# A change to a kernel

A Trainium2 kernel in Tile. Each change is traced through the code before it is run; then its result is given, and at the end why.

## The inputs

From the reference program:

~~~python
D_MODEL = 1024
BATCH = 1
SEQ = 1024
DEPTH = 1
CHUNK = 64
MIX_W = D_MODEL
FOX_W = MIX_W // 2
LRU_W = MIX_W - FOX_W
FOX_HEADS = 8
FOX_HD = FOX_W // FOX_HEADS
LRU_BLOCKS = 8
LRU_BW = LRU_W // LRU_BLOCKS
LRU_C = 8.0
CONV_K = 4
D_FF = 4 * D_MODEL
Q_BLOCK = 128
LN_EPS = 1e-5
DN_ALPHA = (2.0 * DEPTH) ** 0.25
DN_BETA = (8.0 * DEPTH) ** -0.25
Q_OFF = 0
K_OFF = Q_OFF + FOX_W
V_OFF = K_OFF + FOX_W
LX_OFF = V_OFF + FOX_W
LG_OFF = LX_OFF + LRU_W
FG_OFF = LG_OFF + LRU_W
IN_COLS = FG_OFF + FOX_HEADS
kernel_name = "fox_rglru_macaron_deepnorm_block"
_drawn_inputs = setup_inputs
def setup_inputs(seed: int = 0) -> dict:
    key = jax.random.key(seed)
    ks = iter(jax.random.split(key, 32))
    f32 = jnp.float32
    def nrm(shape, scale):
        return jax.random.normal(next(ks), shape, f32) * scale
    d_in, d_ff = D_MODEL ** -0.5, D_FF ** -0.5
    x = jax.random.normal(next(ks), (BATCH, SEQ, D_MODEL), f32)
    w_in = nrm((DEPTH, D_MODEL, IN_COLS), d_in)
    w_in = w_in.at[:, :, V_OFF:V_OFF + FOX_W].multiply(DN_BETA)
    a0 = jax.random.uniform(next(ks), (DEPTH, LRU_W), f32, 0.9, 0.999)
    p = a0 ** (1.0 / LRU_C)
    lru_lambda = jnp.log(p) - jnp.log1p(-p)
    return {
        "x": x,
        "ffn1_w_gate": nrm((DEPTH, D_MODEL, D_FF), d_in),
        "ffn1_w_up": nrm((DEPTH, D_MODEL, D_FF), d_in),
        "ffn1_w_down": nrm((DEPTH, D_FF, D_MODEL), d_ff * DN_BETA),
        "ln1_g": 1.0 + nrm((DEPTH, D_MODEL), 0.02),
        "ln1_b": nrm((DEPTH, D_MODEL), 0.02),
        "w_in": w_in,
        "b_forget": 3.0 + nrm((DEPTH, FOX_HEADS), 0.1),
        "conv_w": nrm((DEPTH, CONV_K, LRU_W), CONV_K ** -0.5),
        "conv_b": nrm((DEPTH, LRU_W), 0.02),
        "rg_wa": nrm((DEPTH, LRU_BLOCKS, LRU_BW, LRU_BW), LRU_BW ** -0.5),
        "rg_ba": nrm((DEPTH, LRU_BLOCKS, LRU_BW), 0.02),
        "rg_wx": nrm((DEPTH, LRU_BLOCKS, LRU_BW, LRU_BW), LRU_BW ** -0.5),
        "rg_bx": nrm((DEPTH, LRU_BLOCKS, LRU_BW), 0.02),
        "lru_lambda": lru_lambda,
        "w_out": nrm((DEPTH, MIX_W, D_MODEL), (MIX_W ** -0.5) * DN_BETA),
        "ln2_g": 1.0 + nrm((DEPTH, D_MODEL), 0.02),
        "ln2_b": nrm((DEPTH, D_MODEL), 0.02),
        "ffn2_w_gate": nrm((DEPTH, D_MODEL, D_FF), d_in),
        "ffn2_w_up": nrm((DEPTH, D_MODEL, D_FF), d_in),
        "ffn2_w_down": nrm((DEPTH, D_FF, D_MODEL), d_ff * DN_BETA),
        "ln3_g": 1.0 + nrm((DEPTH, D_MODEL), 0.02),
        "ln3_b": nrm((DEPTH, D_MODEL), 0.02),
    }
def setup_inputs(seed=0):
    import zlib
    import numpy as np
    out = dict(_drawn_inputs(seed))
    spreads = {}
    factors = {'ln1_g': 2.671,
     'b_forget': 64.0,
     'rg_ba': 30.05,
     'rg_bx': 28.697,
     'ln2_g': 2.831,
     'ln2_b': 2.847,
     'ln3_g': 7.538,
     'ln3_b': 7.769}
    for name, (base, spread) in spreads.items():
        noise = np.random.default_rng([zlib.crc32(name.encode()), seed]).standard_normal(out[name].shape)
        drawn = base * np.exp(spread * noise) if base else spread * noise
        out[name] = __import__('jax').numpy.asarray(drawn.astype(out[name].dtype))
    for name, factor in factors.items():
        out[name] = (out[name] * factor).astype(out[name].dtype)
    return out
~~~

## The kernel

This version passes the check below. Parts that the changes do not touch are left out, as marked.

~~~python
import math
from contextlib import ExitStack, contextmanager
import concourse.bass as bass
import concourse.tile as tile
from concourse import mybir
from concourse._compat import with_exitstack
from concourse.masks import make_identity
F32 = mybir.dt.float32
F32R = mybir.dt.float32r
I32 = mybir.dt.int32
AF = mybir.ActivationFunctionType
ALU = mybir.AluOpType
PSUM = bass.MemoryType.PSUM
DRAM = bass.MemoryType.DRAM
P = 128
D = 1024
T = 1024
FF = 4096
KT = D // P
NT = T // P
H = 512
FOX = 512
HEADS = 8
Q_OFF, K_OFF, V_OFF, LX_OFF, LG_OFF, FG_OFF = 0, 512, 1024, 1536, 2048, 2560
ALPHA = 2.0 ** 0.25
EPS = 1e-5
VW = 256 + 2 * HEADS
PRODUCTS = {
    1: (4, ("11", "22", ALU.add), ((0, 0, 1), (1, 1, 1))),
    2: (5, ("11", None, None), ((1, 0, 1), (1, 1, -1))),
    3: (0, ("12", "22", ALU.subtract), ((0, 1, 1), (1, 1, 1))),
    4: (3, ("21", "11", ALU.subtract), ((0, 0, 1), (1, 0, 1))),
    5: (6, ("22", None, None), ((0, 0, -1), (0, 1, 1))),
    6: (1, ("11", "12", ALU.add), ((1, 1, 1),)),
    7: (2, ("21", "22", ALU.add), ((0, 0, 1),)),
}
GELU_C = math.sqrt(2.0 / math.pi)
LINE = 64
EDGE = 40
def f32(ap):
    return ap.bitcast(F32)
class Block:
    def __init__(self, ctx, tc):
        self.tc, self.nc, self.ctx = tc, tc.nc, ctx
        self.n = 0
        self.A, self.xT = {}, {}
        def pool(name, bufs=1, **kw):
            return ctx.enter_context(tc.tile_pool(name=name, bufs=bufs, **kw))
        self.edge = pool("edge", side="right")
        self.edge.tile([P, EDGE], F32, name="edge")
        self.const = pool("const")
        self.rawp = pool("rawp", 2)
        self.rowp = pool("rowp", NT)
        self.small = pool("small", 4)
        self.dram = pool("scr", 1, space=DRAM)
        nc = self.nc
        self.ident = self.const.tile([P, P], F32, name="ident")
        make_identity(nc, self.ident)
        self.eps = self.const.tile([P, 1], F32, name="eps")
        nc.vector.memset(self.eps, EPS)
    @contextmanager
    def pool(self, name, bufs=1, **kw):
        with self.tc.tile_pool(name=self.nm(name), bufs=bufs, reuse_waits="tile", **kw) as p:
            yield p
    @contextmanager
    def banks(self):
        with self.pool("bank", 6, space=PSUM) as ps, self.pool("sum", 2, space=PSUM) as xs:
            self.sum_bank = lambda: xs.tile([P, H], F32, tag="x", name=self.nm("x"))
            yield lambda: ps.tile([P, H], F32, tag="b", name=self.nm("b"))
    def fetch(self, dst, src):
        if self.fetched is None:
            self.fetched = self.nc.sync.dma_start(dst, src)
        else:
            with self.tc.issue_after(self.fetched.ins):
                self.fetched = self.nc.sync.dma_start(dst, src)
    def row(self):
        return self.rowp.tile([P, D], F32, tag="row", name=self.nm("row"))
    def open_acc(self, src, half):
        if half == 0:
            self.acc = [self.row() for _ in range(NT)]
        for i in range(4 * half, 4 * half + 4):
            self.fetch(self.acc[i], src[i * P:(i + 1) * P, :])
            self.scale_acc(i)
    def scale_acc(self, i):
        self.nc.scalar.activation(self.acc[i], self.acc[i], AF.Copy, scale=ALPHA)
    @contextmanager
    def psum(self):
        with self.pool("psS", 2, space=PSUM) as self.psS, self.pool("psA", 4, space=PSUM) as self.psA:
            yield
    def nm(self, s):
        self.n += 1
        return f"{s}_{self.n}"
    def s_tile(self):
        return self.psS.tile([P, 2, H], F32, tag="s", name=self.nm("s"))
    def s_banks(self):
        s = self.s_tile()
        return iter([s[:, 0, :], s[:, 1, :]]).__next__
    def a_tile(self):
        return self.psA.tile([P, H], F32, tag="a", name=self.nm("a"))
    def raw(self, shape):
        return self.rawp.tile(shape, F32, tag="raw", name=self.nm("raw"))
    def split(self, src, shape, pool, tag):
        nc = self.nc
        hi = pool.tile(shape, F32R, tag=tag, name=self.nm("hi"))
        lo = pool.tile(shape, F32R, tag=tag, name=self.nm("lo"))
        nc.scalar.copy(hi, src)
        nc.vector.tensor_tensor(lo, src, f32(hi), ALU.subtract)
        return hi, lo
    def split_ws(self, src, k):
        hi, lo = (self.wsp.tile([P, 4 * VW], F32R, tag="ws", name=self.nm("w"))[:, 0:D].rearrange("p (k c) -> p k c", k=k) for _ in range(2))
        self.nc.scalar.copy(hi, src)
        self.nc.vector.tensor_tensor(lo, src, f32(hi), ALU.subtract)
        return hi, lo
    def mm3(self, out, lhs, rhs, first, last, goes_on=False):
        mm = self.nc.tensor.matmul
        (ah, al), (bh, bl) = lhs, rhs
        mm(out, ah, bh, start=first, stop=False, skip_group_check=goes_on)
        mm(out, ah, bl, start=False, stop=False, skip_group_check=goes_on)
        return mm(out, al, bh, start=False, stop=last, skip_group_check=goes_on)
    def open_xT(self, pool, half):
        self.xT[half] = [[pool.tile([P, 4, H], F32R, tag=f"w{2 * n + l}", name=self.nm("xT")) for l in range(2)] for n in range(2)]
    def x_parts(self, half, k):
        return tuple(t[:, k % 4, :] for t in self.xT[half][k // 4])
    def to_xT(self, i, in_s):
        nc = self.nc
        cols = slice((i % 4) * P, (i % 4 + 1) * P)
        bank = self.s_banks() if in_s else self.a_tile
        for half in range(2):
            xh, xl = (t[:, :, cols] for t in self.xT[i // 4][half])
            pt = self.transposed(self.acc[i], half, bank)
            nc.scalar.copy(xh, pt)
            self.mark = nc.vector.tensor_tensor(xl, pt, f32(xh), ALU.subtract)
        self.scale_acc(i)
    def load_gb(self, g, b, gb):
        for t, v in zip(gb, (g, b)):
            self.fetch(t, bass.AP(tensor=v.tensor, offset=v.offset, ap=[[0, P], [1, D]]))
        self.nc.gpsimd.tensor_scalar(gb[0], gb[0], -1.0, 1.0, op0=ALU.mult, op1=ALU.mult)
        self.gb = gb
    def layer_norm(self, i):
        nc, v, gb = self.nc, self.nc.vector, self.gb
        a = self.acc[i]
        st = self.small.tile([P, 2, 6], F32, tag="st", name=self.nm("st"))
        for j in range(2):
            v.bn_stats(st[:, j, :], a[:, j * H:(j + 1) * H])
        s = self.small.tile([P, 8], F32, tag="ln", name=self.nm("ln"))
# ... lines 146 to 154 left out
    def project(self, out, w, half, wsl=slice(0, P)):
        for k in range(KT):
            self.mm3(out, (w[0][:, k, wsl], w[1][:, k, wsl]), self.x_parts(half, k), k == 0, k == KT - 1)
    def down_tile(self, i, f_tiles, scale, halves=(0, 1)):
        ts = slice(i * P, (i + 1) * P)
        for d in halves:
            ds = slice(d * H, (d + 1) * H)
            pa = self.a_tile()
            for n, (h, w) in enumerate(f_tiles):
                self.mm3(pa, tuple(v[:, ts] for v in h), tuple(v[:, ds] for v in w), n == 0, n == len(f_tiles) - 1)
            self.nc.vector.scalar_tensor_tensor(self.acc[i][:, ds], pa, scale, self.acc[i][:, ds], op0=ALU.mult, op1=ALU.add)
    def open_blocks(self, pool, names):
        for n in names:
            t = tuple(pool.tile([P, KT if n == "1" else 4, H], F32R, name=self.nm("A" + n)) for _ in range(2))
            if n == "1":
                self.A["11"] = tuple(v[:, 0:4, :] for v in t)
                self.A["12"] = tuple(v[:, 4:KT, :] for v in t)
            else:
                self.A[n] = t
    def transposed(self, rows, half, bank):
        pt = bank()
        for k in range(4):
            c = (4 * half + k) * P
            self.nc.tensor.transpose(pt[:, k * P:(k + 1) * P], rows[:, c:c + P], self.ident)
        return pt.rearrange("p (k t) -> p k t", t=P)
    def block_parts(self, name, j, src):
        hi, lo = (t[:, :, j * P:(j + 1) * P] for t in self.A[name])
        self.nc.scalar.copy(hi, src)
        self.nc.vector.tensor_tensor(lo, src, f32(hi), ALU.subtract)
    def block_1(self, j, half, rows, bank):
        self.block_parts(("11", "12")[half], j, self.transposed(rows, half, bank))
    def blocks_2(self, rows, bank, t21, s):
        nc, v = self.nc, self.nc.vector
        r1, r2 = rows[0:4], rows[4:NT]
        for j in range(4):
            nc.scalar.copy(t21[j], self.transposed(r2[j], 0, bank))
            a22 = self.transposed(r2[j], 1, bank)
            v.tensor_tensor(s[j], a22, t21[j], ALU.add)
            self.block_parts("s1", j, s[j])
            self.block_parts("22", j, a22)
        yield
        a11 = []
        for j in range(4):
            a11.append(self.transposed(r1[j], 0, bank))
            v.tensor_tensor(s[j], s[j], a11[j], ALU.subtract)
            self.block_parts("s2", j, s[j])
            yield
        for j in range(4):
            v.tensor_tensor(t21[j], a11[j], t21[j], ALU.subtract)
            self.block_parts("s3", j, t21[j])
            yield
        for j in range(4):
            a12 = self.transposed(r1[j], 1, bank)
            v.tensor_tensor(s[j], a12, s[j], ALU.subtract)
            self.block_parts("s4", j, s[j])
            yield
    def gu_views(self, *ws):
        return [w.rearrange("(k p) f -> p k f", p=P) for w in ws]
    def first_raws(self, *ws):
        raws = [self.raw([P, KT, 2 * P]) for _ in ws]
        def load(half):
            ks = slice(4 * half, 4 * half + 4)
            for r, w in zip(raws, self.gu_views(*ws)):
                self.nc.sync.dma_start(r[:, ks, :], w[:, ks, 0:2 * P])
        return raws, load
    def gate_up(self, wg, wu, h_d, rows, bank, tp, wsp, raws, later=(), aside=None):
        nc, v = self.nc, self.nc.vector
        A = self.A
        def block(dt=F32):
            return wsp.tile([P, 4, P], dt, tag="ws", name=self.nm("ws"))
        def two_blocks():
            return block(F32R), block(F32R)
        def parts(src, to=None):
            hi, lo = to or two_blocks()
            nc.scalar.copy(hi, src)
            v.tensor_tensor(lo, src, f32(hi), ALU.subtract)
            return hi, lo
        def less(x, y):
            t = tp.tile([P, 4, P], F32, tag="t", name=self.nm("t"))
            v.tensor_tensor(t, x, y, ALU.subtract)
            return t
        def quarters(r):
            return r[:, 0:4, 0:P], r[:, 0:4, P:], r[:, 4:KT, 0:P], r[:, 4:KT, P:]
        def weights(pair, view, w):
# ... lines 239 to 242 left out
            w["21"] = parts(b21)
            t1 = less(b12, b11)
            t2 = less(b22, t1)
            w["t2"] = parts(t2)
            w["t1"] = parts(t1)
            w["t3"] = parts(less(b22, b12))
            w["22"] = parts(b22)
            w["t4"] = parts(less(b21, t2))
        def first_pair(gate, up):
            both = gate, up
            b = [quarters(r) for r in raws]
            homes = {n: [two_blocks() for _ in both] for n in ("11", "21")}
            t21, s = ([block() for _ in range(4)] for _ in range(2))
            blocks = self.blocks_2(rows, bank, t21, s)
            t = {}
            def fill(m, n, src):
                k = both.index(m)
                m.w[n] = parts(src, homes[n][k] if n in homes else None)
            for m, q in zip(both, b):
                fill(m, "11", q[0])
            gate.one()
            up.one()
            for m, q in zip(both, b):
                t["1", m] = less(q[1], q[0])
                fill(m, "t1", t["1", m])
            if later:
                with self.tc.issue_after(up.mark.ins):
                    later[0]()
            for m, q in zip(both, b):
                fill(m, "21", q[2])
            if later:
                gate.two()
                up.two()
            for m, q in zip(both, b):
                t["2", m] = less(q[3], t["1", m])
            next(blocks)
            if later:
                later[1]()
            else:
                gate.two()
                up.two()
            for m in both:
                m.five()
                next(blocks)
                next(blocks)
            for m, q in zip(both, b):
                fill(m, "t4", less(q[2], t["2", m]))
                m.four_alone()
                if m is gate:
                    for _ in range(4):
                        next(blocks)
            for m in both:
                fill(m, "t2", t["2", m])
                m.six_five()
                next(blocks)
                next(blocks)
            for m, q in zip(both, b):
                fill(m, "t3", less(q[3], q[1]))
                m.seven_four()
            for m, q in zip(both, b):
                fill(m, "22", q[3])
                m.three_alone()
        class Matrix:
            def __init__(m, rows, s1, u, s5):
                m.w, m.s1, m.u, m.s5 = {}, s1, u, s5
                m.c = [r[:, k * H:(k + 1) * H] for k in range(2) for r in rows]
            def product(m, n, a, x=None):
                new = x is None
                if new:
                    x = bank()
                for k in range(4):
                    self.mm3(x, tuple(t[:, k, :] for t in m.w[n]), tuple(t[:, k, :] for t in A[a]), new and k == 0, k == 3, not new)
                return x
            def one(m):
                m.sum = self.sum_bank()
                for k in range(4):
                    m.mark = self.mm3(m.sum, tuple(t[:, k, :] for t in m.w["11"]), tuple(t[:, k, :] for t in A["11"]), k == 0, k == 3)
                nc.scalar.copy(m.s1, m.sum)
            def two(m):
                v.tensor_tensor(m.c[0], m.product("21", "12"), m.s1, ALU.add)
            def six(m):
                nc.scalar.copy(m.u, m.product("t2", "s2", m.sum))
            def five(m):
                m.z = m.product("t1", "s1")
                nc.scalar.copy(m.s5, m.z)
            def seven(m):
                v.tensor_tensor(m.c[3], m.product("t3", "s3", m.sum), m.s5, ALU.add)
            def three(m):
                v.tensor_tensor(m.c[1], m.product("22", "s4", m.z), m.u, ALU.add)
            def four(m):
                nc.scalar.copy(m.c[2], m.product("t4", "22", m.sum))
            def four_alone(m):
                nc.scalar.copy(m.c[2], m.product("t4", "22"))
            def six_five(m):
                m.six()
                v.tensor_tensor(m.c[1], m.u, m.s5, ALU.add)
            def seven_four(m):
                m.seven()
                v.tensor_tensor(m.c[2], m.c[2], m.sum, ALU.add)
            def three_alone(m):
                v.tensor_tensor(m.c[1], m.product("22", "s4"), m.c[1], ALU.add)
        def silu(g):
            for t in g:
                nc.scalar.activation(t, t, AF.Silu)
        def halves(r):
            return r[:, 0:H], r[:, H:]
        pending = None
        for pair in range(FF // P // 2):
            if pair == 0:
                g0, h0, first, fifth, uu, g1, h1, u = (self.row() for _ in range(8))
                homes = list(zip(halves(first), halves(uu), halves(fifth)))
                gate, up = Matrix((g0, g1), *homes[0]), Matrix((h0, h1), *homes[1])
            else:
                g0, g1, uu, h0, h1, u = (self.row() for _ in range(6))
                gate, up = (Matrix(r, r[1][:, 0:H], x, r[0][:, H:]) for r, x in zip(((g0, g1), (h0, h1)), halves(uu)))
            def finish(pair=pair, g=(g0, g1), h=(h0, h1), u=u):
                for x, y in zip(h, g):
                    v.tensor_tensor(x, x, y, ALU.mult)
                (a11, a21), (a12, a22) = (halves(x) for x in h)
                s5 = g[0][:, 0:H]
                v.tensor_tensor(u[:, 0:H], a11, a22, ALU.add)
                v.tensor_tensor(u[:, H:], a21, a22, ALU.add)
                v.tensor_tensor(s5, a11, a12, ALU.add)
                v.tensor_tensor(a21, a21, a11, ALU.subtract)
                v.tensor_tensor(a12, a12, a22, ALU.subtract)
                d = h_d[pair // 4][:, pair % 4].rearrange("r p t -> p r t")
                for n, t in enumerate((*h, u)):
                    nc.gpsimd.dma_start(d[:, 2 * n:2 * n + 2], t.rearrange("p (r t) -> p r t", r=2))
                return nc.gpsimd.dma_start(d[:, 6], s5)
            def end(pair=pair, finish=finish):
                store = finish()
                if aside is not None and pair == 2:
                    with self.tc.issue_after(store.ins):
                        aside()
            if pair == 0:
                first_pair(gate, up)
                silu((g0, g1))
                end()
                continue
            for m, view in zip((gate, up), self.gu_views(wg, wu)):
                weights(pair, view, m.w)
            for m in (gate, up):
                m.one()
                if pending:
                    pending()
                for step in ("two", "six", "five", "seven", "three"):
                    getattr(m, step)()
                def pending(m=m, gate=gate, g=(g0, g1), end=end, last=pair == FF // P // 2 - 1):
                    m.four()
                    if m is gate:
                        silu(g)
                    elif not last:
                        end()
        pending()
        return finish
    def down_ffn(self, wd, h_d, ln, order, vp, wp, finish, src, hooks, tail, after=None):
        nc, v = self.nc, self.nc.vector
        NQ, last = FF // P // 8, len(order) - 1
        wd_v = wd.rearrange("(q two p) d -> two p q d", two=2, p=P)
        with self.pool("dn_gb") as gp, self.pool("dn_b") as bp, self.pool("dn_t", 2) as tp:
            places = {"11": bp, "22": vp, "21": wp, "12": wp}
            blocks, raws, banks = {}, {}, {}
            self.fetched = None
            def load(slot):
                if slot >= NQ * len(order):
                    return
                n, q = divmod(slot, NQ)
                idx, (b, c, _), _ = PRODUCTS[order[n]]
                raws[slot] = self.raw([P, 4, H])
                self.fetch(raws[slot], h_d[q][idx].rearrange("f p t -> p f t"))
                for name in (b, c):
                    if name and (name, q) not in blocks:
                        t = blocks[name, q] = places[name].tile([P, 4, H], F32, tag=f"w{q}", name=self.nm("wd"))
                        j = int(name[1]) - 1
                        self.fetch(t, wd_v[int(name[0]) - 1][:, 4 * q:4 * q + 4, j * H:(j + 1) * H])
            def parts(src, home):
                if home:
                    t = home[0].tile([P, 4, H], F32R, tag=home[1], name=self.nm("ws"))
                    hi, lo = t[:, 0:2, :], t[:, 2:4, :]
                else:
                    hi, lo = (self.wsp.tile([P, 4 * VW], F32R, tag="ws", name=self.nm("ws"))[:, 0:2 * H]
                              .rearrange("p (k c) -> p k c", k=2) for _ in range(2))
                nc.scalar.copy(hi, src)
                self.mark = v.tensor_tensor(lo, src, f32(hi), ALU.subtract)
                return [(hi[:, k, :], lo[:, k, :]) for k in range(2)]
            def operands(n, f):
                q, j = divmod(f, 4)
                k = (f - 4 * NQ + tail) // 2 if n == last else -1
                homes = [(p, f"w{k}") if 0 <= k < 4 else None for p in (vp, wp)]
                b, c, op = PRODUCTS[order[n]][1]
                x = parts(raws[NQ * n + q][:, j:j + 2, :], homes[0])
                y = blocks[b, q][:, j:j + 2, :]
                if c:
                    t = tp.tile([P, 2, H], F32, tag="t", name=self.nm("t"))
                    v.tensor_tensor(t, y, blocks[c, q][:, j:j + 2, :], op)
                    y = t
                return list(zip(x, parts(y, homes[1])))
            def product(n, f, t, x, y):
                self.mm3(banks[n][t], tuple(p[:, t * P:(t + 1) * P] for p in x), y, f == 0, f == 4 * NQ - 1)
            def add(n, t, m, j, sign):
                a = self.acc[4 * m + t][:, j * H:(j + 1) * H]
                v.scalar_tensor_tensor(a, banks[n][t], 0.5 * sign, a, op0=ALU.mult, op1=ALU.add)
            def adds(n, t):
                return [lambda c=c: add(n, t, *c) for c in PRODUCTS[order[n]][2]]
            def norm(i):
                self.layer_norm(i)
            def rest():
                with self.tc.issue_after(self.mark.ins):
                    finish()
            def open_gb():
                self.load_gb(*ln, [gp.tile([P, D], F32, name=self.nm("gb")) for _ in range(2)])
            tasks = {(0, 3): [rest], (1, 0): [lambda: self.open_acc(src, 0)], (2, 0): [lambda: self.open_acc(src, 1)], (3, 8): [open_gb]}
            for n in range(last):
                for t in range(4):
                    tasks[n + 1, (9 if n < 2 else 2) + t] = adds(n, t)
            for (n, f), g in hooks(norm).items():
                tasks.setdefault((n, f), []).extend(g)
            for slot in range(2):
                load(slot)
            for n in range(len(order)):
                if n % 2 == 0:
                    banks[n] = [self.a_tile() for _ in range(4)]
                else:
                    s = [self.s_tile() for _ in range(2)]
                    banks[n] = [s[t // 2][:, t % 2, :] for t in range(4)]
                held = []
                for f in range(4 * NQ):
                    if f % 2 == 0:
                        two = operands(n, f)
                    held.append((f, *two[f % 2]))
                    if n < last or f < 4 * NQ - tail:
                        for t in range(4):
                            product(n, f, t, *held[-1][1:])
                        held = []
                    for g in tasks.get((n, f), []):
# ... lines 478 to 490 left out
    def log1p_exp_neg_abs(self, pool, x, shape):
        nc = self.nc
        e, z, z2, s = (pool.tile(shape, F32, name=self.nm("lp")) for _ in range(4))
# ... lines 494 to 505 left out
    def mixer_consts(self, conv_w, conv_b, wa, ba, wx, bx, lam, b_forget, w_in):
        nc, c = self.nc, self.const
        self.cw = c.tile([P, 4, 4], F32, name="cw")
        for k in range(4):
            nc.gpsimd.dma_start(self.cw[:, :, k], conv_w[k].rearrange("(c p) -> p c", p=P))
        vecs = []
        for nme, v in (("cb", conv_b), ("hba", ba.rearrange("b j -> (b j)")), ("hbx", bx.rearrange("b j -> (b j)")), ("lam", lam)):
            t = c.tile([P, 4], F32, name=nme)
            nc.gpsimd.dma_start(t, v.rearrange("(c p) -> p c", p=P))
            vecs.append(t)
        self.cb, self.hba, self.hbx, lam_t = vecs
        for t in (self.hba, self.hbx):
            nc.vector.tensor_scalar(t, t, 0.5, None, op0=ALU.mult)
        self.sp2 = c.tile([P, 4], F32, name="sp2")
        self.spm4 = c.tile([P, 4], F32, name="spm4")
        l1p = self.log1p_exp_neg_abs(c, lam_t, [P, 4])
        nc.vector.tensor_scalar(lam_t, lam_t, -1.0, 0.0, op0=ALU.mult, op1=ALU.max)
        nc.vector.tensor_tensor(l1p, l1p, lam_t, ALU.add)
        nc.vector.tensor_scalar(self.sp2, l1p, 2.0, None, op0=ALU.mult)
        nc.vector.tensor_scalar(self.spm4, l1p, -4.0, None, op0=ALU.mult)
        self.gate_src = [w.rearrange("(c two) i j -> two c i j", two=2) for w in (wa, wx)]
        self.gate_raw = c.tile([P, 2, P], F32, name="gate_raw")
        nc.gpsimd.memset(self.gate_raw, 0.0)
        self.bf = c.tile([P, HEADS], F32, name="bf")
        nc.gpsimd.dma_start(self.bf, bass.AP(tensor=b_forget.tensor, offset=b_forget.offset, ap=[[0, P], [1, HEADS]]))
        wr = c.tile([P, KT, HEADS], F32, name="wfr")
        nc.gpsimd.dma_start(wr, w_in.rearrange("(k p) f -> p k f", p=P)[:, :, FG_OFF:FG_OFF + HEADS])
        self.fgz = c.tile([P, HEADS, NT], F32, name="fgz")
        self.wf = wr
        self.tri = c.tile([P, P], F32, name="tri")
        self.ones = c.tile([P, P], F32, name="ones")
        nc.gpsimd.memset(self.ones, 1.0)
        nc.gpsimd.affine_select(self.tri, self.ones, pattern=[[1, P]], compare_op=ALU.is_ge, fill=0.0, base=0, channel_multiplier=-1)
    def gate_w(self, c, tp):
        raw = self.gate_raw
        for n, src in enumerate(self.gate_src):
            for b in range(2):
                self.nc.gpsimd.dma_start(raw[b * 64:(b + 1) * 64, n, b * 64:(b + 1) * 64], src[b, c])
        return self.split(raw, [P, 2, P], tp, "gw")
    def lru(self, c, half, s, tp, mix, state, between):
        nc, v = self.nc, self.nc.vector
        def tmp(tag, shape=(P, H), dt=F32):
            return tp.tile(list(shape), dt, tag=tag, name=self.nm(tag))
        zx = tp.tile([P, H + LINE], F32, tag="zx", name=self.nm("zx"))[:, 0:H + 3]
# ... lines 550 to 554 left out
        if half == 0:
            state["z"] = self.small.tile([P, 3], F32, tag="zc", name=self.nm("zc"))
# ... lines 557 to 590 left out
        if half == 0:
            state["h"] = self.small.tile([P, 1], F32, tag="hc", name=self.nm("hc"))
# ... lines 593 to 597 left out
    def forget(self):
# ... lines 599 to 615 left out
        self.cum_d = self.dram.tile([HEADS, T], F32, name="cum_d")
        nc.sync.dma_start(self.cum_d.rearrange("h (i t) -> (h i) t", t=P), ct)
    def columns(self, w_in, *offs):
        r = self.raw([P, 2, KT, P])
        for n, off in enumerate(offs):
            self.nc.sync.dma_start(r[:, n], w_in.rearrange("(k p) f -> p k f", p=P)[:, :, off:off + P])
        return [self.split_ws(r[:, n], KT) for n in range(2)]
    def mixer_in(self, w_in, lw, qw, later):
        nc = self.nc
        wv = w_in.rearrange("(k p) f -> p k f", p=P)
        self.q_d, self.k_d = (self.dram.tile([HEADS // 2, 2, P, T], F32, name=f"{n}_d") for n in "qk")
        self.v_d = self.dram.tile([HEADS, T, P], F32, name="v_d")
        self.mix_lru = []
        with self.tc.tile_pool(name="lru_t", bufs=1, reuse_waits="tile") as tp, \
                self.tc.tile_pool(name="lru_g", bufs=4, reuse_waits="tile") as gp, \
                self.tc.tile_pool(name="ev", bufs=3, reuse_waits="tile") as ev:
            def lru_half(c, half):
                s = self.s_tile()
                self.project(s[:, 0, :], lw[0], half)
                self.project(s[:, 1, :], lw[1], half)
                for g in later[:2]:
                    g()
                self.lru(c, half, s, tp, mix, state, lambda: qk_half(c, half))
            def qk_half(c, half):
# ... lines 640 to 646 left out
                for n, (scale, dst) in enumerate(zip((-0.125, 1.0), (self.q_d, self.k_d))):
                    hl = [ev.tile([P, H], F32R, tag="ev", name=self.nm("ev")) for _ in range(2)]
# ... lines 649 to 652 left out
            def v_tile(i):
# ... lines 654 to 666 left out
                hl = ev.tile([P, 4, 2, 64], F32R, tag="ev", name=self.nm("evv"))
# ... lines 668 to 674 left out
            for c in range(4):
                mix = tuple(self.hp.tile([P, T], F32R, tag="h", name=self.nm("mix")) for _ in range(2))
# ... lines 677 to 693 left out
                for g in range(2):
                    ks = slice(4 * g, 4 * g + 4)
                    hi, lo = (self.wsp.tile([P, 4, VW], F32R, tag="ws", name=self.nm("wv")) for _ in range(2))
# ... lines 697 to 707 left out
    def out_w(self, w_out, row0):
        wv = w_out.rearrange("(f p) d -> p f d", p=P)
        for c in range(2):
            r = self.raw([P, 2, D])
            f0 = row0 // P + 2 * c
            self.nc.sync.dma_start(r, wv[:, f0:f0 + 2, :])
            for j in range(2):
                yield tuple(t[:, 0, :] for t in self.split_ws(r[:, j:j + 1, :], 1))
    def attention(self, w_out, mixp, ln, normed):
# ... lines 717 to 719 left out
        with self.pool("att_p", 3) as pp, self.pool("att_t", 1) as tp, self.pool("att_pt", 6) as ptp, self.pool("att_qk", 2, side="right") as qkp:
            def load(h):
                cum = qkp.tile([P, T], F32, tag="cum", name=self.nm("cum"))
                q, kh, kl = (qkp.tile([P, T], F32R, tag=t, name=self.nm(t)) for t in ("q", "kh", "kl"))
                vt = qkp.tile([P, NT, P], F32R, tag="v", name=self.nm("v"))
# ... lines 725 to 734 left out
            def probs(h, i):
# ... lines 736 to 745 left out
                p = pp.tile([P, T], F32, tag="p", name=self.nm("p"))
                nc.gpsimd.affine_select(cum[:, ts], cum[:, ts], pattern=[[-1, P]], compare_op=ALU.is_ge, fill=1e30, base=0, channel_multiplier=1)
                m = self.small.tile([P, 4], F32, tag="m", name=self.nm("m"))
# ... lines 749 to 753 left out
            def to_pT(h, i, p):
                if i % 2:
                    pts[h, i // 2] = [tuple(ptp.tile([P, 4, 256], F32R, tag="pt", name=self.nm("pt")) for _ in range(2))
# ... lines 757 to 789 left out
            mix_d = [self.dram.tile([2, P, T], F32, name=f"mix{c}_d") for c in range(3)]
# ... lines 791 to 794 left out
            MIXES = 46, 48, 52
            fill = [(i, d) for i in range(NT) for d in range(2)]
            AHEAD = 3
            heads[0] = load(0)
            def out_tile():
                i, d = tiles.pop(0)
                self.down_tile(i, list(zip(mix + [mixes[3]], w_fox)), 1.0, (d,))
                if d:
                    self.layer_norm(i)
                    normed(i)
            for n in range(len(units) + AHEAD + 1):
                if n < len(units):
# ... lines 807 to 809 left out
                    if i == NT - 1:
                        if h % 2 == 0:
                            outs[h // 2] = tp.tile([P, T], F32, tag="o", name=self.nm("o"))
                        else:
                            mixes[h // 2] = tuple(mixp.tile([P, T], F32R, tag="h", name=self.nm("mix")) for _ in range(2))
# ... lines 815 to 817 left out
                if 0 <= n - AHEAD - 1 < len(units):
                    h, i = units[n - AHEAD - 1]
                    if i % 2 == 0:
                        values(h, i // 2)
                        if h == HEADS - 1:
                            tiles += [(i + 1, 0), (i + 1, 1), (i, 0), (i, 1)]
                if fill and (n < 2 or n % 8 in (2, 3, 4)):
                    i, d = fill.pop(0)
                    self.down_tile(i, lru_tiles, 1.0, (d,))
                if 45 <= n < 53 and n % 2:
                    w_fox.append(next(w_steps))
                if n in MIXES:
                    mix.append(tuple(self.hp.tile([P, T], F32R, tag="h", name=self.nm("mix")) for _ in range(2)))
                    for l in range(2):
                        nc.sync.dma_start(f32(mix[-1][l]), mix_d[len(mix) - 1][l])
                    if len(mix) == 3:
                        self.load_gb(*ln, [self.hp.tile([P, T], F32, tag="h", name=self.nm("gb")) for _ in range(2)])
# ... lines 835 to 838 left out
def kernel_body(
    ctx: ExitStack,
    tc: tile.TileContext,
    x, ffn1_w_gate, ffn1_w_up, ffn1_w_down, ln1_g, ln1_b, w_in, b_forget, conv_w, conv_b,
    rg_wa, rg_ba, rg_wx, rg_bx, lru_lambda, w_out, ln2_g, ln2_b,
    ffn2_w_gate, ffn2_w_up, ffn2_w_down, ln3_g, ln3_b,
    out,
):
    nc = tc.nc
    blk = Block(ctx, tc)
    xf = x[0]
    h_d = [[blk.dram.tile([7, 4, P, H], F32, name=f"h{n}{q}_d") for q in range(4)] for n in range(2)]
    x2_d = blk.dram.tile([T, D], F32, name="x2_d")
    REST = ("s1", "s2", "s4", "s3")
    with blk.pool("xl", side="right") as xl, blk.pool("x1") as x1, blk.pool("gu_t", 4) as tp, blk.pool("x22") as x22, \
            blk.pool("gu_ws", 16) as wsp, blk.banks() as bank, ExitStack() as inner:
        blk.open_blocks(x1, ("1",))
        blk.open_blocks(x22, ("22",))
        blk.open_blocks(xl, ("s3", "s1", "s2"))
        rows = [blk.row() for _ in range(4)]
        x2 = inner.enter_context(ExitStack())
        xp = x2.enter_context(blk.pool("x2", 4, side="right"))
        rows += [xp.tile([P, D], F32, tag="x2", name=blk.nm("x2")) for _ in range(4)]
        def open_s4():
            x2.close()
            blk.open_blocks(inner.enter_context(blk.pool("s4", side="right")), ("s4",))
        raws, load = blk.first_raws(ffn1_w_gate[0], ffn1_w_up[0])
        warm = bank()
        for _ in range(12):
            nc.tensor.transpose(warm[:, 0:P], blk.ident, blk.ident)
        for half in range(2):
            for i in range(4):
                nc.sync.dma_start(rows[i][:, half * H:(half + 1) * H], xf[i * P:(i + 1) * P, half * H:(half + 1) * H])
            load(half)
        for i in range(4, NT):
            nc.sync.dma_start(rows[i], xf[i * P:(i + 1) * P, :])
        def block_1(half):
            for j in range(4):
                blk.block_1(j, half, rows[j], bank)
        block_1(0)
        finish = blk.gate_up(ffn1_w_gate[0], ffn1_w_up[0], h_d[0], rows, bank, tp, wsp, raws, (lambda: block_1(1), open_s4), lambda: blk.mixer_consts(
            conv_w[0], conv_b[0], rg_wa[0], rg_ba[0], rg_wx[0], rg_bx[0], lru_lambda[0], b_forget[0], w_in[0]))
    with blk.psum():
        left = ExitStack()
        blk.wsp = left.enter_context(blk.pool("mx_ws", 8))
        with blk.pool("dn_v", side="right") as vp, blk.pool("dn_w", side="right") as wp:
            first = []
            def hooks(norm):
                def xT(i, in_s):
                    return lambda: blk.to_xT(i, in_s)
                def lru_columns():
                    first.append(blk.columns(w_in[0], LX_OFF, LG_OFF))
                n = [lambda i=i: norm(i) for i in range(4)]
                return {
                    (5, 0): [lambda: blk.open_xT(vp, 0)], (5, 7): [n[0]], (5, 11): [n[1], xT(0, False)], (5, 15): [xT(1, False)],
                    (6, 3): [n[2]], (6, 7): [n[3], xT(2, True)], (6, 11): [xT(3, True)], (6, 13): [lru_columns],
                }
            blk.down_ffn(ffn1_w_down[0], h_d[0], (ln1_g[0], ln1_b[0]), (5, 1, 4, 7, 3, 6, 2), vp, wp, finish, xf, hooks, 0)
            blk.open_xT(wp, 1)
            first.append(blk.columns(w_in[0], Q_OFF, K_OFF))
            blk.hp = left.enter_context(blk.pool("mx", 8))
            blk.mixer_in(w_in[0], *first, [lambda i=i: blk.to_xT(i, False) for i in range(4, NT)])
        mp = left.enter_context(blk.pool("mxp", 2))
        blk.fetched = None
        tiles, out_tile = blk.attention(w_out[0], mp, (ln2_g[0], ln2_b[0]),
                      lambda i: nc.gpsimd.dma_start(x2_d[(i + 4) % NT * P:((i + 4) % NT + 1) * P, :], blk.acc[i]))
        rows = blk.acc[4:] + blk.acc[:4]
        right = ExitStack()
        xr = right.enter_context(blk.pool("xr", side="right"))
        wsp = right.enter_context(blk.pool("gu_ws", 16, side="right"))
        blk.open_blocks(xr, ("22", "1"))
        for j in range(4):
            bank = blk.s_banks()
            for half in range(2):
                blk.block_1(j, half, rows[j], bank)
            if tiles:
                out_tile()
        while tiles:
            out_tile()
        left.close()
    with blk.pool("xl") as xl, blk.pool("gu_t", 4) as tp, blk.banks() as bank:
        blk.open_blocks(xl, REST)
        raws, load = blk.first_raws(ffn2_w_gate[0], ffn2_w_up[0])
        load(0)
        load(1)
        finish = blk.gate_up(ffn2_w_gate[0], ffn2_w_up[0], h_d[1], rows, bank, tp, wsp, raws)
    right.close()
    with blk.psum(), blk.pool("dn_ws", 10) as blk.wsp, blk.pool("dn_v", side="right") as vp, blk.pool("dn_w", side="right") as wp:
        def store(i):
            t = (i + 4) % NT
            nc.sync.dma_start(out[0, t * P:(t + 1) * P, :], blk.acc[i])
        def hooks(norm):
            n = [lambda i=i: (norm(i), store(i)) for i in range(4)]
            return {(5, 7): [n[0]], (5, 13): [n[1]], (7, 0): [n[2]], (7, 1): [n[3]]}
        blk.down_ffn(ffn2_w_down[0], h_d[1], (ln3_g[0], ln3_b[0]), (5, 1, 4, 7, 3, 6, 2), vp, wp, finish, x2_d, hooks, 10, store)
_INS = ['x', 'ffn1_w_gate', 'ffn1_w_up', 'ffn1_w_down', 'ln1_g', 'ln1_b', 'w_in', 'b_forget', 'conv_w', 'conv_b',
        'rg_wa', 'rg_ba', 'rg_wx', 'rg_bx', 'lru_lambda', 'w_out', 'ln2_g', 'ln2_b',
        'ffn2_w_gate', 'ffn2_w_up', 'ffn2_w_down', 'ln3_g', 'ln3_b']
_OUTS = [((1, T, D), 'float32')]
def kernel(**inputs):
    import numpy as _np
    import concourse.bacc as _bacc
    import concourse.tile as _tile
    from concourse import mybir as _mybir
    from concourse.bass_utils import run_bass_kernel_spmd as _run
    nc = _bacc.Bacc("TRN2", target_bir_lowering=False, num_devices=1)
    arrays, args = {}, []
    for name in _INS:
        a = _np.ascontiguousarray(inputs[name])
        arrays[f"in_{name}_dram"] = a
        args.append(nc.dram_tensor(f"in_{name}_dram", a.shape, _mybir.dt.from_np(a.dtype), kind="ExternalInput").ap())
    for i, (shape, dtype) in enumerate(_OUTS):
        dt = _mybir.dt.from_np(_np.dtype(dtype))
        args.append(nc.dram_tensor(f"out_{i}_dram", shape, dt, kind="ExternalOutput").ap())
    with _tile.TileContext(nc) as tc:
        kernel_body(tc, *args)
    r = _run(nc, [arrays], core_ids=[0])
    return r.results[0]["out_0_dram"]
~~~

## The check

Each version is built for the chip and then run in the instruction-level simulator with its race detector on. The run must end, and the outputs must be finite and agree with the reference within bounds. A version can fail by a data race, a semaphore race, a deadlock, NaN or inf, wrong values, a read of memory that it has not written, or a refusal by the build. The simulator fills memory that was never written with NaN and refuses most reads of bytes that still belong to an earlier tile. Tile gives a tile its slot at its first write; tiles of one tag take their slots in the order in which the code first writes them, while other ready work may be reordered; a deadlock over slots is found when the kernel is built.

## Change 1, to the kernel above

~~~diff
--- before.py
+++ after.py
@@ -1,5 +1,5 @@
 import math
-from contextlib import ExitStack, contextmanager
+from contextlib import ExitStack, contextmanager, nullcontext
 import concourse.bass as bass
 import concourse.tile as tile
 from concourse import mybir
@@ -36,6 +36,7 @@
 }
 GELU_C = math.sqrt(2.0 / math.pi)
 LINE = 64
+ENGINES = {mybir.EngineType.PE, mybir.EngineType.DVE, mybir.EngineType.Activation}
 EDGE = 40
 def f32(ap):
     return ap.bitcast(F32)
@@ -186,13 +187,15 @@
     def blocks_2(self, rows, bank, t21, s):
         nc, v = self.nc, self.nc.vector
         r1, r2 = rows[0:4], rows[4:NT]
+        a22 = []
         for j in range(4):
             nc.scalar.copy(t21[j], self.transposed(r2[j], 0, bank))
-            a22 = self.transposed(r2[j], 1, bank)
-            v.tensor_tensor(s[j], a22, t21[j], ALU.add)
+            a22.append(self.transposed(r2[j], 1, bank))
+            v.tensor_tensor(s[j], a22[j], t21[j], ALU.add)
             self.block_parts("s1", j, s[j])
-            self.block_parts("22", j, a22)
-        yield
+            for k in ((0,), (1,), (), (2, 3))[j]:
+                self.block_parts("22", k, a22[k])
+            yield
         a11 = []
         for j in range(4):
             a11.append(self.transposed(r1[j], 0, bank))
@@ -258,58 +261,68 @@
             def fill(m, n, src):
                 k = both.index(m)
                 m.w[n] = parts(src, homes[n][k] if n in homes else None)
+            def steps(n):
+                for _ in range(n):
+                    next(blocks)
+            if later:
+                later[0](0)
             for m, q in zip(both, b):
                 fill(m, "11", q[0])
             gate.one()
+            for m, q in zip(both, b):
+                t["1", m] = less(q[1], q[0])
+            if later:
+                later[0](1)
             up.one()
             for m, q in zip(both, b):
-                t["1", m] = less(q[1], q[0])
                 fill(m, "t1", t["1", m])
-            if later:
-                with self.tc.issue_after(up.mark.ins):
-                    later[0]()
+                fill(m, "21", q[2])
             for m, q in zip(both, b):
-                fill(m, "21", q[2])
+                t["2", m] = less(q[3], t["1", m])
             if later:
                 gate.two()
+                steps(1)
                 up.two()
-            for m, q in zip(both, b):
-                t["2", m] = less(q[3], t["1", m])
-            next(blocks)
-            if later:
+                steps(3)
                 later[1]()
             else:
+                steps(4)
                 gate.two()
                 up.two()
-            for m in both:
-                m.five()
-                next(blocks)
-                next(blocks)
-            for m, q in zip(both, b):
-                fill(m, "t4", less(q[2], t["2", m]))
-                m.four_alone()
-                if m is gate:
-                    for _ in range(4):
-                        next(blocks)
-            for m in both:
-                fill(m, "t2", t["2", m])
-                m.six_five()
-                next(blocks)
-                next(blocks)
-            for m, q in zip(both, b):
-                fill(m, "t3", less(q[3], q[1]))
-                m.seven_four()
+            x = bank()
+            steps(2)
+            gate.five(x)
+            fill(gate, "t4", less(b[0][2], t["2", gate]))
+            x = bank()
+            steps(2)
+            up.five(x)
+            fill(up, "t4", less(b[1][2], t["2", up]))
+            gate.four_alone()
+            steps(2)
+            fill(gate, "t2", t["2", gate])
+            up.four_alone()
+            steps(2)
+            gate.six_five()
+            fill(up, "t2", t["2", up])
+            homes["22"] = [two_blocks() for _ in both]
+            fill(gate, "t3", less(b[0][3], b[0][1]))
+            up.six_five()
+            steps(2)
+            fill(up, "t3", less(b[1][3], b[1][1]))
+            gate.seven_four()
+            steps(2)
+            up.seven_four()
             for m, q in zip(both, b):
                 fill(m, "22", q[3])
+            for m in both:
                 m.three_alone()
         class Matrix:
             def __init__(m, rows, s1, u, s5):
                 m.w, m.s1, m.u, m.s5 = {}, s1, u, s5
                 m.c = [r[:, k * H:(k + 1) * H] for k in range(2) for r in rows]
-            def product(m, n, a, x=None):
-                new = x is None
-                if new:
-                    x = bank()
+            def product(m, n, a, x=None, new=False):
+                if x is None:
+                    x, new = bank(), True
                 for k in range(4):
                     self.mm3(x, tuple(t[:, k, :] for t in m.w[n]), tuple(t[:, k, :] for t in A[a]), new and k == 0, k == 3, not new)
                 return x
@@ -322,8 +335,8 @@
                 v.tensor_tensor(m.c[0], m.product("21", "12"), m.s1, ALU.add)
             def six(m):
                 nc.scalar.copy(m.u, m.product("t2", "s2", m.sum))
-            def five(m):
-                m.z = m.product("t1", "s1")
+            def five(m, x=None):
+                m.z = m.product("t1", "s1", x, x is not None)
                 nc.scalar.copy(m.s5, m.z)
             def seven(m):
                 v.tensor_tensor(m.c[3], m.product("t3", "s3", m.sum), m.s5, ALU.add)
@@ -335,12 +348,12 @@
                 nc.scalar.copy(m.c[2], m.product("t4", "22"))
             def six_five(m):
                 m.six()
-                v.tensor_tensor(m.c[1], m.u, m.s5, ALU.add)
+                v.tensor_tensor(m.u, m.u, m.s5, ALU.add)
             def seven_four(m):
                 m.seven()
                 v.tensor_tensor(m.c[2], m.c[2], m.sum, ALU.add)
             def three_alone(m):
-                v.tensor_tensor(m.c[1], m.product("22", "s4"), m.c[1], ALU.add)
+                v.tensor_tensor(m.c[1], m.product("22", "s4"), m.u, ALU.add)
         def silu(g):
             for t in g:
                 nc.scalar.activation(t, t, AF.Silu)
@@ -349,8 +362,8 @@
         pending = None
         for pair in range(FF // P // 2):
             if pair == 0:
-                g0, h0, first, fifth, uu, g1, h1, u = (self.row() for _ in range(8))
-                homes = list(zip(halves(first), halves(uu), halves(fifth)))
+                g0, h0, first, fifth, g1, h1, u = (self.row() for _ in range(7))
+                homes = list(zip(halves(first), halves(first), halves(fifth)))
                 gate, up = Matrix((g0, g1), *homes[0]), Matrix((h0, h1), *homes[1])
             else:
                 g0, g1, uu, h0, h1, u = (self.row() for _ in range(6))
@@ -375,7 +388,8 @@
                     with self.tc.issue_after(store.ins):
                         aside()
             if pair == 0:
-                first_pair(gate, up)
+                with self.tc.manual_schedule(engines=ENGINES) if later else nullcontext():
+                    first_pair(gate, up)
                 silu((g0, g1))
                 end()
                 continue
@@ -875,8 +889,7 @@
         def block_1(half):
             for j in range(4):
                 blk.block_1(j, half, rows[j], bank)
-        block_1(0)
-        finish = blk.gate_up(ffn1_w_gate[0], ffn1_w_up[0], h_d[0], rows, bank, tp, wsp, raws, (lambda: block_1(1), open_s4), lambda: blk.mixer_consts(
+        finish = blk.gate_up(ffn1_w_gate[0], ffn1_w_up[0], h_d[0], rows, bank, tp, wsp, raws, (block_1, open_s4), lambda: blk.mixer_consts(
             conv_w[0], conv_b[0], rg_wa[0], rg_ba[0], rg_wx[0], rg_bx[0], lru_lambda[0], b_forget[0], w_in[0]))
     with blk.psum():
         left = ExitStack()
~~~

### Trace

1. The diff, hunk by hunk.
 - Import `nullcontext`; new constant `ENGINES` of PE, DVE and Activation.
 - `blocks_2`: `a22` becomes a list, "22" parts are written in the order 0, 1, none, (2, 3), and the first loop yields four times instead of once (bank tag "b", ws tiles `t21`, `s`).
 - `first_pair`: new order of fills, products and steps; `block_1` is called inside it; homes for "22"; `issue_after` is gone.
 - `product` and `five` accept a ready bank `x`.
 - `six_five` writes its sum to `m.u`; `three_alone` adds `m.u`.
 - Pair 0 takes 7 rows instead of 8; `s1` and `u` are the same half of `first`.
 - `first_pair` runs under `manual_schedule` in FFN 1 only.
 - The body passes `block_1` itself and no longer calls `block_1(0)` first.

2. Generator count. `blocks_2` now yields 4 (s1/22) + 4 (s2) + 4 (s3) + 4 (s4) = 16 times. The caller in FFN 1 makes 1+3, then 2, 2, 2, 2, 2, 2 = 16. In FFN 2 it makes 4 and then the same 12 = 16. No StopIteration arises, and the last yield stands after `block_parts("s4", 3, ...)`, so all of s4 is written.

3. Are all columns of "22" written? `((0,), (1,), (), (2, 3))[j]`: j=0 writes block 0, j=1 block 1, j=2 none, j=3 blocks 2 and 3. At j=3 `a22[2]` and `a22[3]` both exist. Complete after four steps.

4. Does each product read finished operands, in code order?
 - `one` reads "11": `later[0](0)` has filled A11 and `fill(m, "11")` the weights.
 - `two` reads "12": `later[0](1)` precedes it. In FFN 2 both halves were made by the body loop over `blk.block_1`.
 - `five` reads s1: four steps done, then two more.
 - `four_alone` reads A22 and t4: gate's t4 is filled before `gate.four_alone()`, up's likewise.
 - `gate.six_five` reads s2: 12 steps are done, and s2 was complete at 8.
 - `gate.seven_four` comes after 14 steps and reads s3, complete at 12.
 - `three_alone` comes after 16 and reads s4.
 The weight indices also agree: b[0] is gate and b[1] is up; t4 is q2 − t2 and t3 is q3 − q1, as before.

5. Arithmetic of `c[1]`. Before: u + s5, then + product 3. Now `v.tensor_tensor(m.u, m.u, m.s5)` and `c[1]` = product 3 + `m.u`. The sum is unchanged. `seven` still reads `m.s5`, which nobody overwrites, and `m.sum` still collects one, six, seven. `c[2]` = product 4 plus the final sum, unchanged.

6. `s1` and `u` share a half. For gate both are `first[:, 0:H]`. `s1` is written in `one`, read in `two`, and `u` is written in `six`, after `two`. Could six's copy overtake the read? Tile tracks a write after a read on the tile, and code order is two before six. The halves of gate and up are disjoint. Later pairs still receive `uu` halves with `s1 = r[1][:, 0:H]`.

7. PSUM flags. `five(x)` passes new = True, so `start` is set at k=0 and skip_group_check is False, as when `product` took the bank itself. In later pairs `five()` has x None, so `product` sets new to True. `six` and `seven` pass `m.sum` with new False, accumulating onto `one`'s group. The sum bank has its own pool, so no other tile's start clears it; per the Trainium skill's PSUM page, start clears bits for its own bank only, so `five` in another bank leaves the sum's bits set.

8. Bank slots (6), since in-order engines could deadlock. `block_1` evacuates each bank at once. First loop at j=3: `a22[2]`, `a22[3]` and one t21 bank = 3. After two s2 steps: a11[0], a11[1]; gate.five makes 3. After two more: 4 held, up.five makes 5, released by the `s5` copy since `m.z` has no other reader here. `gate.four_alone` makes 5 again. The s3 steps free the a11 banks. Even counting `x` from its `bank()` call, the peak stays at 5.

9. ws slots (16) in FFN 1, code order. "11" 4 live, freed by both `one`s → 0. t1: 4; "21": 8. gate.two → 6; step 1 adds t21[0], s[0] → 8; up.two → 6; three steps → 12. gate.five → 10, t4 gate → 12, up.five → 10, t4 up → 12, gate.four → 10. s3 for j=0,1 frees two t21 → 8; t2 gate → 10; up.four → 8; s3 j=2,3 → 6. gate.six → 4; t2 up → 6; t3 gate → 8; up.six → 6; s4 j=0,1 → 4; t3 up → 6; and so down to 0 before "22" takes 4. The "22" homes claim slots only at first write; even if claimed at the call, 8 + 4 = 12 fit.

10. ws in FFN 2: "11" freed by the `one` matmuls, t1 4 + "21" 4 + t21 and s 8 = 16 live after `steps(4)`, exactly the pool. The next ws write is t4 gate, after gate.two, up.two and gate.five, which free 6. Do these need anything that waits for t4? `two` needs rows, treated next.

11. tp slots (4). t1 ×2, t2 ×2 = 4; t1 dies after its fill and the t2 subtraction. Then t2 ×2 plus one temporary for t4 = 3. For t3 likewise at most 3 (t2 gate is already consumed). Fits in both FFNs.

12. Row slots (8) in FFN 1. Four x rows sit in "row"; r2 is in "x2". First writes: `first` (s1), g0, h0 (`c[0]`), `fifth` (s5) fill slots 5 to 8. The next new row is g1, at `gate.seven_four` through `c[3]`. By then s4 steps j=0,1 have made the last transposes of rows[0] and rows[1], so a slot is free. h1, at `up.seven_four`, follows all s4 steps. Had `six_five` still written `c[1]`, g1 would be needed before the s4 steps and in-order engines would block; the change to `m.u` removes that.

13. Rows in FFN 2: all eight slots hold x rows, so the `s1` copy has no slot at `gate.one()`. Does that deadlock? Here the context is `nullcontext()`, so other ready work can pass. The r2 transposes need banks, ws (step 10 reaches 16 without `first`) and A blocks, none needing `s1`. They free four rows: `first`, g0, h0, `fifth`. g1 then comes after rows[0] is finished. The chain closes.

14. Is x2 closed at the right point? `later[1]()` runs after four steps, when each r2 row has had both transposes; s4 tiles are first written eight steps later. The two pools are 16 KiB each, the same stack place as before.

15. After pair 0: `u` is the eighth row still, written in `finish` when x rows are free. `first` dies at `three_alone`. Pair 1 waits only on pair 0's own work. Removed waits: `issue_after` imposed order only; data dependencies remain.

16. Does the manual order itself contain a cycle? PE, DVE and Activation follow one code order, and steps 8, 9, 11 and 12 show that each claim in that order is met by earlier instructions. DMA loads of rows and raws are issued before and need nothing from the region. How `manual_schedule` treats a pool closed and opened inside it is not printed and is not guessed at. `weights` is partly left out, but it serves only later pairs.

17. Weighing. No fault found in data, counts or slots. The riskiest new access is the first write of g1 under in-order engines; it is closed by `steps(2)` standing before `gate.seven_four()` and by `six_five` writing `m.u`. The shared half of `first` is closed by `two` reading before `six` writes. The forecast is a pass, with remaining doubt on the builder's manual scheduling.

Verdict before the run: it passes the check (chance of passing: 86 in 100).

### Result

The version passed the check. It also gave the right result on a Trainium2 chip.

## Why change 1 passed

A near version deadlocked:

~~~text
DeadlockException: Deadlock detected!
Tile raw_125_670 (needed by I-671, InstDMACopy from kernel.py::243) is waiting for a slot of tag 'raw' of pool 'rawp' (bufs=2); all of that tag's slots are held by raw_27_131, raw_28_132.
Tile row_35_167 (needed by I-523, InstTensorTensor from kernel.py::351) is waiting for a slot of tag 'row' of pool 'rowp' (bufs=8); all of that tag's slots are held by row_18_120, row_19_121, row_20_122, row_21_123, row_30_162, row_31_163, row_33_165, row_34_166.
If the tiles on a line above must be live at the same time, raise bufs= for their tag or give some of them another tag.
  line 966, in kernel: with _tile.TileContext(nc) as tc:
~~~

From that version to this one:

~~~diff
--- before.py
+++ after.py
@@ -349,10 +349,10 @@
             def six_five(m):
                 m.six()
-                v.tensor_tensor(m.c[1], m.u, m.s5, ALU.add)
+                v.tensor_tensor(m.u, m.u, m.s5, ALU.add)
             def seven_four(m):
                 m.seven()
                 v.tensor_tensor(m.c[2], m.c[2], m.sum, ALU.add)
             def three_alone(m):
-                v.tensor_tensor(m.c[1], m.product("22", "s4"), m.c[1], ALU.add)
+                v.tensor_tensor(m.c[1], m.product("22", "s4"), m.u, ALU.add)
         def silu(g):
             for t in g:
@@ -363,6 +363,6 @@
         for pair in range(FF // P // 2):
             if pair == 0:
-                g0, h0, first, fifth, uu, g1, h1, u = (self.row() for _ in range(8))
-                homes = list(zip(halves(first), halves(uu), halves(fifth)))
+                g0, h0, first, fifth, g1, h1, u = (self.row() for _ in range(7))
+                homes = list(zip(halves(first), halves(first), halves(fifth)))
                 gate, up = Matrix((g0, g1), *homes[0]), Matrix((h0, h1), *homes[1])
             else:
~~~

The weak place is the first write of `g1`. In pair 0 of FFN 1 the tag `row` has 8 slots: four x rows, then `first`, `g0`, `h0` and `fifth`. `gate.six_five()` comes before the s4 steps, which transpose the x rows for the last time.

Here `v.tensor_tensor(m.u, m.u, m.s5, ALU.add)` stays in `first`, already live. `g1` is first written through `c[3]` in `gate.seven_four()`, after 14 steps, so `rows[0]` and `rows[1]` have had their last transpose.

The near version wrote `m.c[1]`, the left half of `g1`, in `six_five`. Counting `self.row()` calls makes `row_35_167` `g1`. The holders are the x rows 18 to 21, `g0` (30), `h0` (31), `fifth` (33) and `uu` (34); `first` (32) had gone and `uu` likely took its slot. The add waits for an x row, and the transposes that would free one stand later in the manual order. `raw_125_670` likely follows from this: the two raws feed later fills.

The deciding rule, more live tiles of one tag than slots under a fixed order, comes from the message and the code. Sharing `first` lowers the count of rows, but alone it would still leave eight held at a `c[1]` write (not run).

The trace in hindsight. The forecast was right. Step 12 decided it: it placed `g1` at `gate.seven_four`, and predicted that a `c[1]` write in `six_five` would block, which the near run shows.

Step 15 is false in "`u` is the eighth row still": pair 0 makes 7 rows and `u` is the seventh. The step counts, bank peak of 5 and ws counts recount correctly.

Step 16 takes it as given that `manual_schedule` holds the three engines to code order, though its body is not printed; the near version's deadlock agrees with that. How it treats a pool closed and opened inside it the step left open; the pass settles that closing `x2` and opening `s4` inside it builds and gives right values. The pass also settles the FFN 2 slot chain of step 13.

To carry over. When a change fixes the engines' order over a pool that is exactly full, find the first write of each new tile and check that the last reader of some held tile stands before it in that order.
